# A change to a kernel

A Trainium2 kernel in raw Bass. Each change is traced through the code before it is run; then its result is given, and at the end why.

## The inputs

From the reference program:

~~~python
D_MODEL = 1024
BATCH = 1
SEQ = 512
DEPTH = 1
HEAD_DIM = 64
D_MIX = D_MODEL
A_HEADS = D_MIX // 2 // HEAD_DIM
A_KV = A_HEADS // 4
B_HEADS = D_MIX // 2 // HEAD_DIM
B_KV = B_HEADS // 4
D_A = A_HEADS * HEAD_DIM
D_B = B_HEADS * HEAD_DIM
KV_A = A_KV * HEAD_DIM
KV_B = B_KV * HEAD_DIM
N_HEADS_TOTAL = A_HEADS + B_HEADS
SWA_WINDOW = 128
ATTN_BLOCK = 128
CMP_LEN = 32
CMP_STRIDE = 16
CMP_HIDDEN = 256
SEL_LEN = 64
SEL_TOPK = 16
NSA_WINDOW = 512
NSA_Q_CHUNK = 32
N_NSA_BRANCHES = 3
N_BUCKETS = 32
MAX_DISTANCE = 128
FORCE_BONUS = 1e4
EPS = 1e-6
PROJ_SIZES = (D_A, KV_A, KV_A, D_A,
              D_B, KV_B, KV_B, KV_B, KV_B, KV_B, KV_B, D_B, B_HEADS * N_NSA_BRANCHES)
D_PROJ = sum(PROJ_SIZES)
DEPTH_2 = 2
GRID_W = 64
CTX_LEN = 256
N_MIXERS = 4
NORM_EPS = 1e-6
ROPE_THETA = 10000.0
BLOCK = 128
NEG_INF = -1e30
DIFF_HEADS = D_MODEL // (2 * HEAD_DIM)
DIFF_V_DIM = 2 * HEAD_DIM
DIFF_QK_WIDTH = 2 * DIFF_HEADS * HEAD_DIM
DIFF_V_WIDTH = DIFF_HEADS * DIFF_V_DIM
def setup_inputs(seed=0):
    out = dict(first_inputs(seed))
    for name, value in second_inputs(seed + 1).items():
        if name != "x":
            out[name + "_2"] = value
    return out
def setup_inputs(seed=0):
    import zlib
    import numpy as np
    out = dict(_drawn_inputs(seed))
    spreads = {}
    factors = {'b_ada': 8.0,
     'norm_gain': 5.069,
     'b_nsa_gate': 8.0,
     'q_gain_a': 8.0,
     'k_gain_a': 8.0,
     'sinks': 30.008,
     'q_gain_b': 8.0,
     'k_gain_cmp': 8.0,
     'k_gain_sel': 8.0,
     'k_gain_win': 8.0,
     'cmp_pos_k': 8.0,
     'w_cmp_k1': 4.762,
     'w_cmp_k2': 4.931,
     'rel_bias': 3.548,
     'diff_q_norm_2': 8.0,
     'diff_k_norm_2': 8.0,
     'diff_lam_q1_2': 64.0,
     'diff_lam_k1_2': 64.0,
     'diff_lam_q2_2': 8.0,
     'diff_lam_k2_2': 8.0,
     'diff_subln_2': 30.443,
     'norm2_2': 8.0}
    for name, (base, spread) in spreads.items():
        noise = np.random.default_rng([zlib.crc32(name.encode()), seed]).standard_normal(out[name].shape)
        drawn = base * np.exp(spread * noise) if base else spread * noise
        out[name] = jnp.asarray(drawn.astype(out[name].dtype))
    for name, factor in factors.items():
        out[name] = (out[name] * factor).astype(out[name].dtype)
    return out
~~~

## The kernel

This version passes the check below. Parts that the changes do not touch are left out, as marked.

~~~python
from contextlib import ExitStack
import numpy as np
import concourse.bass as bass
from concourse import mybir
F32 = mybir.dt.float32
F32R = mybir.dt.float32r
ALU = mybir.AluOpType
ACT = mybir.ActivationFunctionType
AX = mybir.AxisListType
P = 128
D = 1024
S = 512
CTX = 256
KEYS = S + CTX
KT = D // P
QT = S // P
HD = 64
FF = 2816
FT = FF // P
NC = (S - 32) // 16 + 1
NCP = 32
# ... lines 22 to 25 left out
LN_AND_EXP = 6
SILU = 18
QA, KA, VA, ZA, QB, KC, VC, KSEL, VSEL, KWIN, VWIN, ZB, GB = 0, 4, 5, 6, 10, 14, 15, 16, 17, 18, 19, 20, 24
NGATE = 24
V_BADA, V_C, V_C2, V_CC, V_NG, V_N1, V_N2, V_CONV = 0, 24, 32, 40, 48, 56, 72, 88
V_QA, V_KA, V_QB, V_KCMP, V_KSEL, V_KWIN, V_DQ, V_DK, V_SUB, V_LAM = 112, 113, 114, 115, 116, 117, 118, 119, 120, 121
V_ADAB, V_POSK, V_POSV = 128, 224, 240
C_ID, C_BLK, C_ONE, C_ROT, C_MASK, C_HOT, C_HEAD, C_COS, C_SIN = 0, 128, 256, 384, 512, 768, 1408, 1424, 1680
C_KEEP = 768
C_ALL = 1936
STAGES = [
    ("x_in", 1, 0, 8, 0, 0),
    ("mods1", 1, 0, 0, 4, 0),
# ... lines 39 to 48 stand in the diff
    ("att", 1, 12, 0, 36, 6),
    ("w_out2", 1, 4, 0, 0, 0),
    ("norm_c", 1, 0, 0, 1, 0),
# ... lines 52 to 79 left out
P_DIFF, P_UP = START["diff"][0], START["up0"][0]
def slot(p):
    return (p - P_DIFF + 2) % 4 if P_DIFF <= p < P_UP else p % 2
def previous(p):
    for q in range(p - 1, -1, -1):
        if slot(q) == slot(p):
# ... lines 86 to 91 stand in the diff
NEXT_TILES = [("K", 0), ("K", 1), ("K", 2), ("V", 0), ("V", 1), ("V", 2), ("Q", 0), ("Q", 1)]
TILES = [(g, k, a) for g in range(GROUPS) for k, a in (NEXT_TILES if g else FIRST_TILES)]
LEAD = 9
STEPS = LEAD + UNITS_D + 1
FILL_BANK = [2, 3, 4, 5, 6, 7, 2, 0] + [0] * 24
def block_of(n):
    g, kind, _ = TILES[n]
# ... lines 99 to 125 left out
ATT = [(j, qt, g, 0) for j in range(4) for qt in range(QT) for g in range(2)]
N_A = len(ATT)
# ... lines 128 to 138 left out
OUT_AT = 40
# ... lines 140 to 148 left out
PARTS = [("w_ada", 0, 2, False)] + [("ada_w_2", 0, q, q < 2) for q in range(6)] + [("ada_w_2", 1, q, False) for q in range(6)]
A_SLOTS = 3
def sums_before(n):
    return sum(16 if p[3] else 8 for p in PARTS[:n])
def sums_done(i):
    n, k = divmod(i, KT)
    return sums_before(n) + (2 * k + 2 if PARTS[n][3] else k + 1)
class At:
    def __init__(self, stage, i=0):
        self.g0, self.t0, self.u0, self.n0, self.pg, self.pt, self.pu, self.pn = START[stage]
# ... lines 159 to 166 stand in the diff
        return (self.t0 + t) // 2 + (self.pt // 2) * self.i
    def small(self, u):
        return self.u0 + u + self.pu * self.i
    def norm(self, n):
        return self.n0 + n + self.pn * self.i
def wait(eng, sem, value):
    if isinstance(value, int) and value <= 0:
        return
    eng.wait_ge(sem, value)
def hybrid_then_diff_conv(nc, ins, consts, dist_rows, dist_table, out):
    with ExitStack() as ctx:
        def sb(name, shape, dt=F32, stack=ctx):
            return stack.enter_context(nc.sbuf_tensor(name, shape, dt))
        def sem(name):
            return ctx.enter_context(nc.semaphore(name))
        H = sb("H", [P, KT, S])
        WS = sb("WS", [P, 2, 8, P])
        WH = sb("WH", [P, 2, 8, P], F32R)
        WL = sb("WL", [P, 2, 8, P], F32R)
        CN = sb("CN", [P, C_KEEP])
        VT = sb("VT", [P, 256])
        AW = sb("AW", [P, A_SLOTS, 1024])
        AA = sb("AA", [P, 2, 1024])
        SQ = sb("SQ", [P, 2, S])
        RAW = sb("RAW", [P, 2, S])
        LT = sb("LT", [P, S])
        RS = sb("RS", [P, 2, S])
        SS = sb("SS", [P, S])
        GN = sb("GN", [P, 8])
        CS = sb("CS", [P, 24])
        M1 = sb("M1", [P, 24])
# ... lines 198 to 200 left out
        EPSC = sb("EPSC", [P, 1])
        SM = sb("SM", [P, 64])
        MARK = sb("MARK", [1, 4])
        GBB = sb("GBB", [P, NGATE])
        SINK = sb("SINK", [P, 8])
        GD = sb("GD", [P, 2, HD])
        DS = sb("DS", [P, 116])
        IDENT, BLK, ONES, ROT = (CN[:, c:c + P] for c in (C_ID, C_BLK, C_ONE, C_ROT))
        one = ExitStack()
# ... lines 210 to 216 left out
        Y = sb("Y", [P, KT, S], F32, one)
        A1H = sb("A1H", [P, KT, S], F32R, one)
        A1L = sb("A1L", [P, KT, S], F32R, one)
        AC = sb("AC", [P, 1024], F32, one)
        KCN = sb("KCN", [P, 2, NCP], F32, one)
        VCP = sb("VCP", [NCP, 2, HD], F32, one)
        ON = sb("ON", [P, QT, P], F32, one)
        OC = sb("OC", [P, QT, 2, HD], F32, one)
        GT = sb("GT", [P, QT, NGATE], F32, one)
        GF = sb("GF", [NGATE, S], F32, one)
        with ExitStack() as compress:
            with ExitStack() as raw:
                KCR = sb("KCR", [P, 2, S], F32, raw)
            XBL = sb("XBL", [P, 2, 16, 2 * NC], F32R, compress)
# ... lines 231 to 239 stand in the diff
        PT = sb("PT", [P, 2, S], F32, one)
        QB_T = sb("QB_T", [P, 4, S], F32, one)
        TBB = sb("TBB", [P, 2, 2, S], F32, one)
        QA_T = sb("QA_T", [P, 4, S], F32, one)
        TBA = sb("TBA", [P, 8, 2 * P + 1], F32, one)
        VZ = sb("VZ", [P, S], F32, one)
# ... lines 246 to 249 left out
        two = ExitStack()
# ... lines 251 to 274 left out
        four = ExitStack()
# ... lines 276 to 285 left out
        PS = ctx.enter_context(nc.psum_tensor("PS", [P, 8, S], F32))
        SMALL = 7
        SIDE = 1
        OB = 7
        ROW = 2
        ROWS = 5
        FLAT = PS[:, :, :].rearrange("p b s -> p (b s)")
        const_in, x_in, vec_in, row_in, ctx_in, rope_in, extra_in = (sem(n) for n in (
            "const_in", "x_in", "vec_in", "row_in", "ctx_in", "rope_in", "extra_in"))
        vec_zero, eps_set = sem("vec_zero"), sem("eps_set")
        w_loaded = [sem(f"w_loaded{s}") for s in range(2)]
        w_hi, w_lo, w_used = sem("w_hi"), sem("w_lo"), sem("w_used")
        tile_done = sem("tile_done")
        acc_free = [sem(f"acc_free{b}") for b in range(2)]
        small_done, small_free = sem("small_done"), sem("small_free")
        sq_ready, raw_ready, rs_ready, nrm_out = sem("sq_ready"), sem("raw_ready"), sem("rs_ready"), sem("nrm_out")
        ada_loaded = [sem(f"ada_loaded{k}") for k in range(KT)]
        ada_used = sem("ada_used")
# ... lines 304 to 310 stand in the diff
        t2_in = [sem(f"t2_in{kv}") for kv in range(2)]
        xb_add, xb_hi, xb_lo, w2_in, cmp_sq, cmp_rs, cmp_out = (sem(n) for n in (
            "xb_add", "xb_hi", "xb_lo", "w2_in", "cmp_sq", "cmp_rs", "cmp_out"))
        gate_exp, gate_add, gate_out = sem("gate_exp"), sem("gate_add"), sem("gate_out")
        gate_turned, gate_in = sem("gate_turned"), sem("gate_in")
        cz_zero, zero_col, fill_free = (sem(n) for n in ("cz_zero", "zero_col", "fill_free"))
# ... lines 317 to 320 left out
        table_a, table_b = sem("table_a"), [sem(f"table_b{i}") for i in range(2)]
# ... lines 322 to 338 left out
        def passes(eng, stage):
            n = [it for name, it, *_ in STAGES if name == stage][0]
            for i in range(n):
                yield At(stage, i), not (stage == last_weights and i == n - 1)
        def one(tensor, i, f=1, o=0):
            if isinstance(i, int):
                return tensor[:, f * i + o, :]
            return tensor[:, bass.ds(f * i + o, 1), :].rearrange("p o c -> p (o c)")
        def view(t, *dims):
            return bass.AP(t.tensor, t.offset, [t.ap[0]] + [list(d) for d in dims])
        def weights(p):
            s = slot(p)
            return (WH[:, s, :, :], WL[:, s, :, :]) if s < 2 else (XH[:, s - 2, :, :], XL[:, s - 2, :, :])
# ... lines 352 to 367 left out
        def small(c, n=1):
            return DS[:, c:c + n]
        def loads_of(p):
            n = 0
            for q in range(p % 2, p + 1, 2):
                four = P_DIFF <= q < P_DIFF + 24 and (q - P_DIFF) // 2 % 3 != 1
# ... lines 374 to 380 stand in the diff
            return w.rearrange("(k p) n -> p k n", p=P)[:, :, c]
        def acc(a, t):
            return (a.t0 + t) % 2
        def wait_accs(eng, stage):
            a = At(stage)
            for t in range(2):
                eng.wait_ge(acc_free[(a.t0 + t) % 2], a.tile_round(t))
        def send(sp):
            wait_accs(sp, "end")
            sp.dma_start(out[0].rearrange("(t p) d -> p t d", p=P), OUT[:, :, :]).then_inc(out_sent, 16)
            sp.wait_ge(out_sent, 16)
# ... lines 392 to 427 left out
        def rows_in(eng, share):
            for v, src in small_rows()[share::2]:
# ... lines 430 to 434 left out
                eng.dma_start(dst, src).then_inc(vec_in, 16)
        @block.sync
        def _(sp):
            sp.dma_start(CN[:, :], consts[:, 0:C_KEEP]).then_inc(const_in, 16)
            sp.wait_ge(vec_zero, 1)
            rows_in(sp, 0)
            sp.dma_start(HOT[:, :], consts[0:34, C_HOT:C_HOT + 640]).then_inc(row_in, 16)
            sp.dma_start(RB[0:32, :], ins["rel_bias"]).then_inc(row_in, 16)
            sp.dma_start(RB[32:34, :], consts[32:34, C_HEAD:C_HEAD + 16]).then_inc(row_in, 16)
            w_ada = ins["w_ada"][0].rearrange("(k p) n -> k p n", p=P)
            for k in range(KT):
# ... lines 446 to 462 stand in the diff
                w = w_in.rearrange("(k p) n -> p k n", p=P)
# ... lines 464 to 482 stand in the diff
                    head_pair(a, i, QB * P + n * HD)
                else:
                    panel(a, i, columns(w_in, {"K1": KSEL, "V1": VSEL, "K2": KWIN, "V2": VWIN}[f"{kind}{n}"] * P))
            w = ins["w_out"][0].rearrange("(b g t d) n -> b g d t n", b=2, g=2, d=HD)
            for half in range(2):
                for c in range(4):
                    p = At("att").panel(8 + c) if half == 0 else At("w_out2").panel(c)
                    wait(sp, w_lo, p - 1)
                    stage = WS[:, p % 2, :, :].rearrange("p a b -> p (a b)").rearrange("p (k c) -> p k c", k=4)
                    for g in range(2):
                        sp.dma_start(stage[g * HD:(g + 1) * HD, :, :], w[half, g, :, :, 2 * P * c:2 * P * (c + 1)])\
                            .then_inc(w_loaded[p % 2], 16)
            w = ins["diff_w_qkv_2"][0].rearrange("(k p) n -> p k n", p=P)
            def staged(p, *parts):
                wait(sp, w_lo, p - 1)
                stage = WS[:, p % 2, :, :].rearrange("p a b -> p (a b)").rearrange("p (k c) -> p k c", k=4)
# ... lines 499 to 537 left out
        def _(pool):
            pool.memset(VEC[:, :, :], 0.0).then_inc(vec_zero, 1)
            pool.memset(EPSC[:, :], EPS).then_inc(eps_set, 1)
            pool.wait_ge(cs_ready, 1)
            pool.wait_ge(small_free, At("ada_a").small(0) + 1)
            pool.wait_ge(rows_out, 16)
            pool.memset(VCP[:, :, :], 0.0).then_inc(cz_zero, 1)
            pool.memset(KCN[:, :, :], 0.0).then_inc(cz_zero, 1)
            def load_part(i):
                n, k = divmod(i, KT)
                name, layer, q, _ = PARTS[n]
                if i >= A_SLOTS:
# ... lines 550 to 556 stand in the diff
                for g in range(2):
                    t2 = T2[:, kv, g, :]
# ... lines 559 to 567 stand in the diff
            mm, tp = pe.matmul, pe.transpose
            def take_panel(a, j):
                pe.wait_ge(w_lo, a.panel(j) + 1)
                return slot(a.panel(j))
            def take_acc(a, t):
                b = (a.t0 + t) % 2
                wait(pe, acc_free[b], a.tile_round(t))
                return b
            def small_bank(a):
                return PS[:, SIDE if a.stage == "att" else SMALL, :]
            def take_small(a, u):
                wait(pe, small_free, a.small(u))
                return small_bank(a)
            def product(out_ap, s, act_hi, act_lo, kts=KT, k0=0, start=True, stop=True):
                for k in range(kts):
                    mm(out_ap, WL[:, s, k, :], act_hi(k0 + k), start=start and k == 0, stop=False)
                    mm(out_ap, WH[:, s, k, :], act_lo(k0 + k), start=False, stop=False)
                    m = mm(out_ap, WH[:, s, k, :], act_hi(k0 + k), start=False, stop=stop and k == kts - 1)
                return m
            def tiles_of(t):
                return lambda k: t[:, k, :]
            def linear(a, j, t, hi, lo, ready=None, base=0):
                s, b = take_panel(a, j), take_acc(a, t)
                for k in range(KT):
                    if ready is not None:
                        pe.wait_ge(ready, base + k + 1)
                    mm(PS[:, b, :], WL[:, s, k, :], hi[:, k, 0:S], start=(k == 0), stop=False)
                    mm(PS[:, b, :], WH[:, s, k, :], lo[:, k, 0:S], start=False, stop=False)
                    m = mm(PS[:, b, :], WH[:, s, k, :], hi[:, k, 0:S], start=False, stop=(k == KT - 1))
                m.then_inc(w_used, 1)
# ... lines 598 to 618 left out
            def add_part(a, u, n):
                pe.wait_ge(part_sum, sums_before(n + 1))
                add_up(a, u, AA[:, n % 2, :])
# ... lines 622 to 648 left out
            def add_square(f):
                pe.wait_ge(h_sq, f + 1)
                m = mm(PS[:, SMALL, :], ONES, SQ[:, f % 2, :], start=(f == 0), stop=(f == KT - 1))
                m.then_inc(ss_add if f < KT - 1 else small_done, 1)
            for f in range(KT):
                turn_in(At("x_in"), f, XS, QT)
                if f:
                    add_square(f - 1)
            add_square(KT - 1)
            pe.wait_ge(ada_used, 8)
# ... lines 659 to 694 stand in the diff
                mm(PS[0:NGATE, b, :], WL[:, s, k, 0:NGATE], A1H[:, k, :], start=(k == 0), stop=False)
# ... lines 696 to 701 stand in the diff
                    m = tp(bank[:, t * P:(t + 1) * P], VZ[:, t * P:(t + 1) * P], IDENT)
# ... lines 703 to 720 stand in the diff
            att = At("att")
            def att_small(name):
# ... lines 723 to 725 left out
            def logits(v):
                pp, qt, g, x = ATT[v]
                k0, k1 = span(x, qt)
                if v >= ROWS:
                    pe.wait_ge(pt_out, v - ROWS + 1)
# ... lines 731 to 817 left out
            def fill_panel(v):
                f = v // 4
                if v % 4 == 3:
                    return
                if v % 4 == 0:
                    take_panel(att, f)
                    wait(pe, fill_free, f)
                s = slot(att.panel(f))
                for k in ((0, 1, 2), (3, 4, 5), (6, 7))[v % 4]:
                    mm(PS[:, 0, :], WL[:, s, k, :], A1H[:, k, :], start=(k == 0), stop=False)
                    mm(PS[:, 0, :], WH[:, s, k, :], A1L[:, k, :], start=False, stop=False)
                    m = mm(PS[:, 0, :], WH[:, s, k, :], A1H[:, k, :], start=False, stop=(k == KT - 1))
                if v % 4 == 2:
                    m.then_inc(w_used, 1)
# ... lines 832 to 841 left out
            def fill_out(v):
                t, o = divmod(v - OUT_AT, 7)
                if o not in OUT_STEPS:
                    return
                p = att.panel(8 + t // 2)
                if o == 0:
                    take_panel(att, 8 + t // 2)
                    pe.wait_ge(fill_free, 8 + t)
                m = mix_rows(0, p, t, [OUT_STEPS.index(o)])
                if o == OUT_STEPS[-1]:
                    m.then_inc(w_used if t % 2 else out_done, 1)
            pe.wait_ge(zero_col, 1)
# ... lines 854 to 856 left out
            for v in range(N_ATT):
                turn(v)
# ... lines 859 to 873 stand in the diff
            for q in range(4):
                for t in range(2):
                    for tt in range(2):
                        o, f = t * CTX + tt * P, 2 * q + t
                        m = tp(PS[:, 2 + q, o:o + P], XC[:, tt, f * P:(f + 1) * P], IDENT)
                m.then_inc(ctx_turned, 1)
            turn_pair(7)
            def out_part(t, ks):
                p = At("w_out2").panel(t // 2)
                pe.wait_ge(w_lo, p + 1)
# ... lines 884 to 1077 left out
            for a, _ in passes(pe, "conv_out"):
                if a.i == 1:
                    add_part(At("ada7"), 2, 12)
                for t in range(2):
                    linear(a, t, t, A4H, A4L, y_lo if t == 0 else None, 16)
            ffn(1, 40, 40)
            turn_out(pe, take_acc)
        @block.scalar
        def _(act):
            f = act.activation
# ... lines 1088 to 1107 stand in the diff
                act.wait_ge(acc_free[acc(a, t)], a.tile_round(t) + 1)
                act.wait_ge(ss_add, count - 2)
                f(SQ[:, t % 2, :], src, ACT.Square).then_inc(h_sq, 1)
            def root(a, u, out_ap, scale, done, cols):
                act.wait_ge(small_done, a.small(u) + 1)
                f(LT[:, 0:cols], PS[:, SIDE if a.stage == "att" else SMALL, 0:cols], ACT.Ln, bias=EPSC[:, 0:1], scale=scale).then_inc(small_free, 1)
                act.wait_ge(small_free, a.small(u) + 1)
                f(out_ap, LT[:, 0:cols], ACT.Exp, scale=-0.5).then_inc(done, 1)
            def load_set(which):
                act.add_instruction(mybir.InstLoadActFuncSet(
                    name=nc.get_next_instruction_name(), act_func_set_id=which))
# ... lines 1119 to 1143 left out
            for which, name in enumerate(("diff_q_norm_2", "diff_k_norm_2")):
                for half in range(2):
                    src, dst = ins[name][0], GD[:, which, 32 * half:32 * half + 32]
# ... lines 1147 to 1154 left out
            for k in range(KT):
# ... lines 1156 to 1159 left out
                f(SQ[:, k % 2, :], PS[:, b, :], ACT.Square).then_inc(h_sq, 1)
                f(H[:, k, :], PS[:, b, :], ACT.Copy).then_inc(acc_free[b], 1)
            a = At("mods1")
            act.wait_ge(small_free, a.small(3) + 1)
            act.dma_start(dist_rows, US[:, :]).then_inc(rows_out, 16)
            act.wait_ge(rows_out, 16)
            for head, at, n in ((0, 3 * P - 1, 2 * P), (8, P - 1, S)):
                act.dma_start(dist_table[head:head + 8, :, 0:n],
                              bass.AP(dist_rows.tensor, head * 640 + at, [[640, 8], [-1, P], [1, n]]))\
# ... lines 1169 to 1208 stand in the diff
                f(VP[:, x, :, :].rearrange("p t c -> p (t c)"), PS[:, bank, :], ACT.Copy).then_inc(small_free, 1)
# ... lines 1210 to 1242 stand in the diff
                k0, k1 = span(x, qt)
                n = k1 - k0 + (1 if x == 0 else 0)
                act.wait_ge(z_max, v + 1)
                f(ZP[:, v % 4, 0:n], ZP[:, v % 4, 0:n], ACT.Exp, bias=SM[:, 4 + v % 4:5 + v % 4],
                  scale=-1.0, accum_out=SM[:, 8 + v % 16:9 + v % 16]).then_inc(p_exp, 1)
            def take_turned(v):
# ... lines 1249 to 1253 left out
                f(PT[:, v % 2, 0:k1 - k0], PS[:, ROW + v % ROWS, 0:k1 - k0], ACT.Copy).then_inc(pt_out, 1)
# ... lines 1255 to 1449 left out
            for a, _ in passes(act, "conv_in"):
                for j in range(2):
# ... lines 1452 to 1455 left out
                    f(SQ[:, j, :], PS[:, b, :], ACT.Copy).then_inc(acc_free[b], 1)
# ... lines 1457 to 1462 left out
        @block.vector
        def _(dve):
            tt, ts, stt, copy = dve.tensor_tensor, dve.tensor_scalar, dve.scalar_tensor_tensor, dve.tensor_copy
# ... lines 1466 to 1476 stand in the diff
                dve.wait_ge(h_sq, count + 1)
                wait(dve, ss_add, count - 1)
                tt(SS[:, :], SS[:, :], SQ[:, t % 2, :], ALU.add).then_inc(ss_add, 1)
# ... lines 1480 to 1482 left out
            def add_pieces(first, end):
                for i in range(first, end):
                    n, k = divmod(i, KT)
                    name, _, _, with_context = PARTS[n]
                    before, src = sums_before(n), AW[:, i % A_SLOTS, :]
# ... lines 1488 to 1502 left out
            def take_part(a, u, v, dst, at, read):
                def cut(x, c, n):
                    return x[:, c:c + n] if isinstance(c, int) else x[:, bass.ds(c, n)]
                dve.wait_ge(small_done, a.small(u) + 1)
                bank = PS[:, SIDE if a.stage == "att" else SMALL, :]
                tt(cut(dst, at, 4), bank[:, 0:4], cut(VT, v, 4), ALU.add).then_inc(read, 1)
                tt(cut(dst, at + 4, 4), bank[:, 4:8], cut(VT, v + 4, 4), ALU.add).then_inc(small_free, 1)
# ... lines 1510 to 1566 left out
            dve.wait_ge(small_done, At("ada_a").small(0) + 1)
            tt(M1[:, 0:16], PS[:, SMALL, 0:16], VT[:, V_BADA:V_BADA + 16], ALU.add).then_inc(small_free, 1)
            split(At("kcvc"), 0)
            split(At("kcvc"), 1)
            dve.wait_ge(small_free, At("ada_a").small(0) + 1)
            layer_norm(0, H, A1H, A1L, slice(0, S), M1[:, 8:16], M1[:, 0:8], V_NG)
            a = At("kcvc")
            split(a, 2)
# ... lines 1575 to 1637 stand in the diff
            take_part(At("ada2"), 0, V_ADAB, M2, 0, part_read)
            take_part(At("ada2"), 1, V_ADAB, MC, 0, part_cread)
            att = At("att")
# ... lines 1641 to 1737 left out
            def att_small_taken(name):
# ... lines 1739 to 1746 left out
                elif name == "lam":
# ... lines 1748 to 1750 left out
                    ts(GN[:, G_LAM:G_LAM + 1], GN[:, 5:6], LAM_INIT, None, ALU.subtract).then_inc(lam_out, 1)
# ... lines 1752 to 1757 left out
            def first_residual(t):
                if t % 2:
                    dve.wait_ge(w_used, att.panel(8 + t // 2) + 1)
                else:
# ... lines 1762 to 1767 stand in the diff
                if v + 2 < N_ATT:
                    biased(v + 2)
                if v and v <= N_A and v % 8 == 0:
                    pair_weights(v // 8 - 1)
                    pair_scaled(v // 8 - 1)
                if v > N_A and v % 4 == 0:
# ... lines 1774 to 2082 left out
        for half in range(2):
# ... lines 2084 to 2100 left out
    arrays, ins = {}, {}
# ... lines 2102 to 2104 left out
        ins[name] = nc.dram_tensor(f"in_{name}", a.shape, mybir.dt.from_np(a.dtype), kind="ExternalInput").ap()
# ... lines 2106 to 2108 left out
    dist_table = nc.dram_tensor("distance_table", [16, P, S], F32, kind="Internal").ap()
# ... lines 2110 to 2113 left out
~~~

## The check

Each version is built for the chip and then run in the instruction-level simulator with its race detector on. The run must end, and the outputs must be finite and agree with the reference within bounds. A version can fail by a data race, a semaphore race, a deadlock, NaN or inf, wrong values, a read of memory that it has not written, or a refusal by the build. The simulator fills memory that was never written with NaN and refuses most reads of bytes that still belong to an earlier tile.

## Change 1, to the kernel above

~~~diff
--- before.py
+++ after.py
@@ -39,10 +39,8 @@
     ("norm_a", 1, 0, 0, 1, 0),
     ("ada_a", 1, 0, 0, 1, 0),
     ("kcvc", 1, 2, 2, 0, 0),
-    ("z", 2, 4, 4, 0, 0),
-    ("mlp", 1, 8, 4, 0, 0),
+    ("z", 1, 8, 8, 0, 0),
     ("ada_gate", 1, 0, 0, 1, 0),
-    ("cmp2", 1, 0, 0, 4, 0),
     ("gate", 1, 1, 1, 0, 0),
     ("kvq", 1, 6, 6, 6, 5),
     ("ada2", 1, 0, 0, 2, 0),
@@ -86,6 +84,11 @@
             return q
     return None
 TAKES = (9, 15, 19)
+Z_PIECES = (0, 1, 1, 1, 2, 2, 1, 1, 1)
+HIDDEN_AT = 3
+N_HIDDEN = 8
+def pieces_by(k):
+    return sum(Z_PIECES[:k])
 GROUPS = 4
 UNITS_D = 32
 FIRST_TILES = [("K", 2), ("V", 2), ("K", 0), ("K", 1), ("V", 0), ("V", 1), ("Q", 0), ("Q", 1)]
@@ -159,8 +162,6 @@
         self.i, self.stage = i, stage
     def first(self):
         return self.stage in AFTER_NORM and self.i == 0
-    def ahead(self, j):
-        return self.stage == "mlp" and 1 <= j <= 4
     def panel(self, j):
         return self.g0 + j + self.pg * self.i
     def tile_round(self, t):
@@ -231,9 +232,13 @@
             T2 = sb("T2", [P, 2, 2, S], F32, compress)
             XB = sb("XB", [P, 2, 16, 2, NC], F32, compress)
             XBH = sb("XBH", [P, 2, 16, 2 * NC], F32R, compress)
+            HS = sb("HS", [2 * NC, 2, 2 * P], F32, compress)
             HC = sb("HC", [P, 2, 2, 2 * NC], F32, compress)
             W2 = sb("W2", [P, 2, 2, P], F32, compress)
-            MW = sb("MW", [P, 4, 8, P], F32, compress)
+            CQ = sb("CQ", [P, 3, 2 * NC], F32, compress)
+            MW = sb("MW", [P, 4, 2 * P], F32, compress)
+            MH = sb("MH", [P, 4, 2 * P], F32R, compress)
+            ML = sb("ML", [P, 4, 2 * P], F32R, compress)
         KN = sb("KN", [P, 3, S], F32, one)
         VP = sb("VP", [P, 3, QT, P], F32, one)
         ZP = sb("ZP", [P, 4, S + 2], F32, one)
@@ -304,7 +309,9 @@
         part_in = [sem(f"part_in{s}") for s in range(A_SLOTS)]
         part_sum, part_read, part_cread = sem("part_sum"), sem("part_read"), sem("part_cread")
         cs_ready, gains, rows_out, table_in = sem("cs_ready"), sem("gains"), sem("rows_out"), sem("table_in")
-        ahead_in = sem("ahead_in")
+        m_loaded, m_hi, m_lo, m_used = (sem(n) for n in ("m_loaded", "m_hi", "m_lo", "m_used"))
+        hid_act, hid_turned, hid_in, cmp_k, cmp_v, cmp_raw, cmp_ln, cmp_sum, vc_in = (sem(n) for n in (
+            "hid_act", "hid_turned", "hid_in", "cmp_k", "cmp_v", "cmp_raw", "cmp_ln", "cmp_sum", "vc_in"))
         dist_out, half_done = sem("dist_out"), sem("half_done")
         h_sq, ss_zero, ss_add = sem("h_sq"), sem("ss_zero"), sem("ss_add")
         ln_rs, ln_scale, ln_t, ln_hi, ln_lo = (sem(n) for n in ("ln_rs", "ln_scale", "ln_t", "ln_hi", "ln_lo"))
@@ -374,7 +381,7 @@
                 kvq, att = At("kvq").g0, At("att").g0
                 two = (0 <= q - At("z").g0 < 8 or 2 <= q - kvq < 6 or q - att in (0, 5, 6, 7, 8, 9, 10, 11)
                        or 0 <= q - At("w_out2").g0 < 4)
-                n += 0 if At("mlp").g0 + 1 <= q <= At("mlp").g0 + 4 else 64 if four else 32 if two else 16
+                n += 64 if four else 32 if two else 16
             return n
         def columns(w, c, n=P):
             c = slice(c, c + n) if isinstance(c, int) else bass.ds(c, n)
@@ -446,17 +453,20 @@
                 sp.dma_start(AB[:, k, :], w_ada[k, :, 0:2 * D]).then_inc(ada_loaded[k], 16)
             def panel(a, j, src, kts=8, cols=P):
                 s = a.panel(j) % 2
-                between = 4 if a.stage == "mlp" and j in (5, 6) else 0
-                wait(sp, w_lo, a.panel(j) - 1 - between)
+                wait(sp, w_lo, a.panel(j) - 1)
                 sp.dma_start(WS[:, s, 0:kts, 0:cols], src).then_inc(w_loaded[s], 16)
             w_in = ins["w_in"][0]
             a = At("kcvc")
             panel(a, 0, columns(w_in, KC * P))
             panel(a, 1, columns(w_in, VC * P))
-            hidden = [columns(w[mh * D:(mh + 1) * D, :], ch * P) for w in (ins["w_cmp_k1"][0], ins["w_cmp_v1"][0])
-                      for ch in range(2) for mh in range(2)]
-            for j in range(1, 5):
-                sp.dma_start(MW[:, j - 1, :, :], hidden[j]).then_inc(ahead_in, 16)
+            for half in range(2):
+                sp.dma_start(W2[:, 0, :, half * HD:(half + 1) * HD],
+                             ins["w_cmp_k2"][0].rearrange("(c p) d -> p c d", p=P)).then_inc(w2_in, 16)
+            sp.dma_start(W2[:, 1, :, 0:HD], ins["w_cmp_v2"][0].rearrange("(c p) d -> p c d", p=P)).then_inc(w2_in, 16)
+            def hidden_in(q):
+                w = ins[("w_cmp_k1", "w_cmp_v1")[q // 4]][0][4 * P * (q % 4):4 * P * (q % 4 + 1), :]
+                wait(sp, m_lo, q)
+                sp.dma_start(MW[:, :, :], w.rearrange("(k p) n -> p k n", p=P)).then_inc(m_loaded, 16)
             def head_pair(a, j, c):
                 p = a.panel(j)
                 wait(sp, w_lo, p - 1)
@@ -464,19 +474,23 @@
                 for g in range(2):
                     sp.dma_start(WS[:, p % 2, :, g * HD:(g + 1) * HD], w[:, :, c + 256 * g:c + 256 * g + HD])\
                         .then_inc(w_loaded[p % 2], 16)
-            for a, _ in passes(sp, "z"):
-                for j in range(4):
-                    head_pair(a, j, (ZB if a.i else ZA) * P + j * HD)
-            a = At("mlp")
-            for j in (0, 5, 6, 7):
-                panel(a, j, hidden[j])
+            a = At("z")
+            for j in range(8):
+                head_pair(a, j, (ZB if j >= 4 else ZA) * P + j % 4 * HD)
+                if j >= 5:
+                    hidden_in(j - 5)
             a = At("gate")
             panel(a, 0, columns(w_in, GB * P, NGATE), 8, NGATE)
+            hidden_in(3)
             a = At("kvq")
             panel(a, 0, columns(w_in, KA * P))
+            hidden_in(4)
             panel(a, 1, columns(w_in, VA * P))
+            hidden_in(5)
             for j in range(4):
                 head_pair(a, 2 + j, QA * P + j * HD)
+                if j < 2:
+                    hidden_in(6 + j)
             a = At("att")
             for i, (kind, n) in enumerate(FILLS):
                 if kind == "Q":
@@ -550,7 +564,8 @@
                     pool.wait_ge(part_sum, sums_done(i - A_SLOTS))
                 w = ins[name][layer].rearrange("(k p) n -> k p n", p=P)
                 pool.dma_start(AW[:, i % A_SLOTS, :], w[k, :, q * D:(q + 1) * D]).then_inc(part_in[i % A_SLOTS], 16)
-            for i in range(8):
+            pool.wait_ge(w_lo, At("z").panel(1) + 1)
+            for i in range(A_SLOTS):
                 load_part(i)
             for kv in range(2):
                 pool.wait_ge(t2_in[kv], 64)
@@ -559,9 +574,7 @@
                     src = bass.AP(t2.tensor, t2.offset, [t2.ap[0], [2, 16], [16, NC]])
                     pos = VT[:, V_POSK + 16 * kv:V_POSK + 16 * kv + 16].rearrange("p (m o) -> p m o", o=1)
                     pool.tensor_tensor(XB[:, kv, :, g, :], src, pos.to_broadcast([P, 16, NC]), ALU.add).then_inc(xb_add, 1)
-            for i in range(8, 12):
-                load_part(i)
-            for i in range(12, KT * len(PARTS)):
+            for i in range(A_SLOTS, KT * len(PARTS)):
                 load_part(i)
         @block.tensor
         def _(pe):
@@ -659,36 +672,44 @@
             add_up(At("ada_a"), 0, AA[:, :, :].rearrange("p a n -> p (a n)"), 16)
             a = At("kcvc")
             linear_pair(a, A1H, A1L, 0)
-            for a, _ in passes(pe, "z"):
-                for t in range(4):
-                    linear(a, t, t, A1H, A1L)
-            a = At("mlp")
-            for kv in range(2):
-                pe.wait_ge(xb_lo, kv + 1)
+            def hidden_part(q):
+                kv, quarter = divmod(q, 4)
+                if quarter == 0:
+                    pe.wait_ge(xb_lo, kv + 1)
+                pe.wait_ge(m_lo, q + 1)
+                o = PS[0:2 * NC, 2 + kv, 0:2 * P]
+                for i in range(4):
+                    n = 4 * quarter + i
+                    mm(o, XBH[:, kv, n, :], ML[:, i, :], start=(n == 0), stop=False)
+                    mm(o, XBL[:, kv, n, :], MH[:, i, :], start=False, stop=False)
+                    m = mm(o, XBH[:, kv, n, :], MH[:, i, :], start=False, stop=(n == 15))
+                m.then_inc(m_used, 1)
+            def turn_hidden():
+                pe.wait_ge(hid_act, 2)
+                for kv in range(2):
+                    for ch in range(2):
+                        c = (2 * kv + ch) * 2 * NC
+                        m = tp(PS[:, 5, c:c + 2 * NC], HS[:, kv, ch * P:(ch + 1) * P], IDENT[0:2 * NC, 0:2 * NC])
+                m.then_inc(hid_turned, 1)
+            def compressed_keys():
+                pe.wait_ge(hid_in, 1)
+                pe.wait_ge(w2_in, 16 * 3)
                 for ch in range(2):
-                    b = take_acc(a, kv * 2 + ch)
-                    for mh in range(2):
-                        s = take_panel(a, kv * 4 + ch * 2 + mh)
-                        product(PS[:, b, 0:2 * NC], s, lambda m: XBH[:, kv, m, :], lambda m: XBL[:, kv, m, :],
-                                8, 8 * mh, mh == 0, mh == 1).then_inc(w_used, 1)
-            add_part(At("ada_gate"), 0, 0)
-            a = At("cmp2")
-            for t in (2, 3):
-                pe.wait_ge(acc_free[(At("mlp").t0 + t) % 2], At("mlp").tile_round(t) + 1)
-            pe.wait_ge(w2_in, 16 * 3)
-            take_small(a, 0)
-            for ch in range(2):
-                m = mm(PS[:, SMALL, 0:2 * NC], W2[:, 0, ch, :], HC[:, 0, ch, :], start=(ch == 0), stop=(ch == 1))
-            m.then_inc(small_done, 1)
-            pe.wait_ge(cmp_sq, 1)
-            take_small(a, 1)
-            mm(PS[:, SMALL, 0:2 * NC], BLK, SQ[:, 0, 0:2 * NC], start=True, stop=True).then_inc(small_done, 1)
-            for g in range(2):
-                take_small(a, 2 + g)
-                for ch in range(2):
-                    m = mm(PS[0:NC, SMALL, 0:HD], HC[:, 1, ch, g * NC:(g + 1) * NC], W2[:, 1, ch, 0:HD],
-                           start=(ch == 0), stop=(ch == 1))
-                m.then_inc(small_done, 1)
+                    m = mm(PS[:, 6, 0:2 * NC], W2[:, 0, ch, :], HC[:, 0, ch, :], start=(ch == 0), stop=(ch == 1))
+                m.then_inc(cmp_k, 1)
+                for g in range(2):
+                    for ch in range(2):
+                        m = mm(PS[0:NC, 2, g * HD:(g + 1) * HD], HC[:, 1, ch, g * NC:(g + 1) * NC], W2[:, 1, ch, 0:HD],
+                               start=(ch == 0), stop=(ch == 1))
+                m.then_inc(cmp_v, 1)
+            def compressed_sum():
+                pe.wait_ge(cmp_sq, 1)
+                mm(PS[:, 3, 0:2 * NC], BLK, CQ[:, 0, :], start=True, stop=True).then_inc(cmp_sum, 1)
+            a = At("z")
+            for t in range(8):
+                linear(a, t, t, A1H, A1L)
+                if t >= HIDDEN_AT:
+                    hidden_part(t - HIDDEN_AT)
             a = At("gate")
             s, b = take_panel(a, 0), take_acc(a, 0)
             for k in range(KT):
@@ -696,6 +717,7 @@
                 mm(PS[0:NGATE, b, :], WH[:, s, k, 0:NGATE], A1L[:, k, :], start=False, stop=False)
                 m = mm(PS[0:NGATE, b, :], WH[:, s, k, 0:NGATE], A1H[:, k, :], start=False, stop=(k == KT - 1))
             m.then_inc(w_used, 1)
+            hidden_part(5)
             def turn_values(a, u):
                 bank = take_small(a, u)
                 for t in range(QT):
@@ -703,18 +725,26 @@
                 m.then_inc(small_done, 1)
             a = At("kvq")
             linear(a, 0, 0, A1H, A1L)
-            pe.wait_ge(acc_free[At("gate").t0 % 2], At("gate").tile_round(0) + 1)
+            hidden_part(6)
+            pe.wait_ge(acc_free[acc(At("gate"), 0)], At("gate").tile_round(0) + 1)
             for t in range(QT):
-                m = tp(PS[:, 2, t * NGATE:(t + 1) * NGATE], GF[:, t * P:(t + 1) * P], IDENT[0:NGATE, 0:NGATE])
+                m = tp(PS[:, 4, t * NGATE:(t + 1) * NGATE], GF[:, t * P:(t + 1) * P], IDENT[0:NGATE, 0:NGATE])
             m.then_inc(gate_turned, 1)
+            add_part(At("ada_gate"), 0, 0)
             linear(a, 1, 1, A1H, A1L)
+            hidden_part(7)
             head_sum(a, 0, 0)
             linear(a, 2, 2, A1H, A1L)
             pe.wait_ge(acc_free[acc(a, 1)], a.tile_round(1) + 1)
             turn_values(a, 1)
+            turn_hidden()
             for j in range(1, 4):
                 linear(a, 2 + j, 2 + j, A1H, A1L)
                 head_sum(a, 1 + j, j)
+                if j == 1:
+                    compressed_keys()
+                if j == 2:
+                    compressed_sum()
             head_sum(a, 5, 4)
             add_part(At("ada2"), 0, 1)
             add_context(At("ada2"), 1, 1)
@@ -859,15 +889,15 @@
                 if v % 2 and v + 3 < N_ATT:
                     logits(v + 3)
                     logits(v + 4)
+                if v < N_A:
+                    fill_panel(v)
+                if OUT_AT <= v:
+                    fill_out(v)
                 if v:
                     weigh(v - 1)
                 for name in ATT_SMALLS:
                     if SMALL_AT[name] == v:
                         att_small_work(name)
-                if v < N_A:
-                    fill_panel(v)
-                if OUT_AT <= v:
-                    fill_out(v)
             weigh(N_ATT - 1)
             pe.wait_ge(ctx_in, 16)
             pe.wait_ge(pt_out, N_ATT)
@@ -1088,20 +1118,14 @@
             def split(a, j, more=True):
                 if not more:
                     return
-                if a.ahead(j):
-                    act.wait_ge(ahead_in, 64)
-                    split_panel(a.panel(j), MW[:, j - 1, :, :])
-                else:
-                    split_panel(a.panel(j))
-            def split_panel(p, src=None):
-                if src is None:
-                    act.wait_ge(w_loaded[p % 2], loads_of(p))
-                    src = WS[:, p % 2, :, :]
+                split_panel(a.panel(j))
+            def split_panel(p):
+                act.wait_ge(w_loaded[p % 2], loads_of(p))
                 if previous(p) is None and p >= P_DIFF:
                     act.wait_ge(y_lo, 8)
                 elif previous(p) is not None:
                     act.wait_ge(w_used, previous(p) + 1)
-                f(weights(p)[0], src, ACT.Copy).then_inc(w_hi, 1)
+                f(weights(p)[0], WS[:, p % 2, :, :], ACT.Copy).then_inc(w_hi, 1)
             def panel_done(a, j):
                 act.wait_ge(w_used, a.panel(j) + 1)
             def squares(a, t, count, src):
@@ -1169,40 +1193,41 @@
                     .then_inc(dist_out, 16)
             load_set(LN_AND_EXP)
             layer_norm("norm_a", 0, A1H, slice(0, S), M1, first_panels=At("kcvc"))
+            def split_hidden(q):
+                act.wait_ge(m_loaded, 16 * (q + 1))
+                wait(act, m_used, q)
+                f(MH[:, :, :], MW[:, :, :], ACT.Copy).then_inc(m_hi, 1)
+            def hidden_out(kv):
+                act.wait_ge(m_used, 4 * kv + 4)
+                f(HS[:, kv, :], PS[0:2 * NC, 2 + kv, 0:2 * P], ACT.Silu).then_inc(hid_act, 1)
+            def split_blocks(kv):
+                act.wait_ge(xb_add, 2 * (kv + 1))
+                f(XBH[:, kv, :, :], XB[:, kv, :, :, :].rearrange("p m g n -> p m (g n)"), ACT.Copy).then_inc(xb_hi, 1)
             a = At("kcvc")
             split(a, 2)
+            split(At("z"), 1)
             for kv in range(2):
                 act.wait_ge(acc_free[acc(a, kv)], a.tile_round(kv) + 1)
                 for g in range(2):
                     h = slice(g * HD, (g + 1) * HD)
                     act.dma_start(T2[0:HD, kv, g, :], KCR[h, kv, :]).then_inc(t2_in[kv], 16)
                     act.dma_start(T2[HD:P, kv, g, 0:S - 1], KCR[h, kv, 1:S]).then_inc(t2_in[kv], 16)
-            for half in range(2):
-                act.dma_start(W2[:, 0, :, half * HD:(half + 1) * HD],
-                              ins["w_cmp_k2"][0].rearrange("(c p) d -> p c d", p=P)).then_inc(w2_in, 16)
-            act.dma_start(W2[:, 1, :, 0:HD], ins["w_cmp_v2"][0].rearrange("(c p) d -> p c d", p=P)).then_inc(w2_in, 16)
             load_set(SILU)
-            for a, _ in passes(act, "z"):
-                for t in range(4):
+            a = At("z")
+            for t in range(8):
+                if t:
                     split(a, t + 1)
-                    panel_done(a, t)
-                    f(one(Y, a.i, 4, t), PS[:, acc(a, t), :], ACT.Silu).then_inc(acc_free[acc(a, t)], 1)
-            for kv in range(2):
-                act.wait_ge(xb_add, 2 * (kv + 1))
-                f(XBH[:, kv, :, :], XB[:, kv, :, :, :].rearrange("p m g n -> p m (g n)"), ACT.Copy).then_inc(xb_hi, 1)
-            a = At("mlp")
-            for t in range(4):
-                split(a, 2 * t + 1)
-                split(a, 2 * t + 2)
-                panel_done(a, 2 * t + 1)
-                f(HC[:, t // 2, t % 2, :], PS[:, acc(a, t), 0:2 * NC], ACT.Silu).then_inc(acc_free[acc(a, t)], 1)
-            load_set(LN_AND_EXP)
-            a = At("cmp2")
-            act.wait_ge(small_done, a.small(0) + 1)
-            f(SQ[:, 0, 0:2 * NC], PS[:, SMALL, 0:2 * NC], ACT.Square).then_inc(cmp_sq, 1)
-            root(a, 1, RS[:, 0, 0:2 * NC], 1.0 / HD, cmp_rs, 2 * NC)
+                if t >= HIDDEN_AT:
+                    split_hidden(t - HIDDEN_AT)
+                if t == 7:
+                    hidden_out(0)
+                panel_done(a, t)
+                f(Y[:, t, :], PS[:, acc(a, t), :], ACT.Silu).then_inc(acc_free[acc(a, t)], 1)
+                if t in (2, 3):
+                    split_blocks(t - 2)
             a = At("gate")
             split(a, 1)
+            split_hidden(5)
             def place_values(a, u, x):
                 act.wait_ge(small_done, a.small(u) + 1)
                 bank = SIDE if a.stage == "att" else SMALL
@@ -1210,33 +1235,50 @@
             def stage_values(a, t):
                 panel_done(a, t)
                 f(VZ[:, :], PS[:, acc(a, t), :], ACT.Copy).then_inc(acc_free[acc(a, t)], 1)
-            act.wait_ge(dist_out, 32)
-            act.wait_ge(small_done, At("cmp2").small(3) + 1)
-            act.dma_start(TBA[:, :, 0:2 * P], dist_table[0:8, :, 0:2 * P].rearrange("h p n -> p h n")).then_inc(table_a, 16)
             def load_table(j):
                 act.dma_start(TBB[:, j % 2, :, :],
                               bass.AP(dist_table.tensor, dist_table.offset + (8 + j) * P * S, [[S, P], [4 * P * S, 2], [1, S]]))\
                     .then_inc(table_b[j % 2], 16)
-            load_table(0)
-            load_table(1)
             a = At("kvq")
             split(a, 1)
+            split_hidden(6)
             panel_done(a, 0)
             head_square(a, 0, PS[:, acc(a, 0), :])
+            split(a, 2)
+            split_hidden(7)
+            stage_values(a, 1)
+            split(a, 3)
+            hidden_out(1)
+            load_set(LN_AND_EXP)
             act.wait_ge(gate_in, 1)
             f(GT[:, :, :], GT[:, :, :], ACT.Exp, scale=-1.0).then_inc(gate_exp, 1)
-            split(a, 2)
-            stage_values(a, 1)
+            act.wait_ge(dist_out, 32)
+            act.dma_start(TBA[:, :, 0:2 * P], dist_table[0:8, :, 0:2 * P].rearrange("h p n -> p h n")).then_inc(table_a, 16)
             head_root(a, 0, 0)
             for j in range(4):
-                split(a, 3 + j)
+                if j:
+                    split(a, 3 + j)
                 if j == 1:
                     place_values(a, 1, 0)
+                    act.wait_ge(hid_turned, 1)
+                    f(HC[:, :, :, :].rearrange("p k c n -> p (k c n)"), PS[:, 5, 0:8 * NC], ACT.Copy).then_inc(hid_in, 1)
+                if j == 2:
+                    act.wait_ge(cmp_k, 1)
+                    f(CQ[:, 0, :], PS[:, 6, 0:2 * NC], ACT.Square).then_inc(cmp_sq, 1)
+                if j == 3:
+                    act.wait_ge(cmp_sum, 1)
+                    f(CQ[:, 0, :], PS[:, 3, 0:2 * NC], ACT.Ln, bias=EPSC[:, 0:1], scale=1.0 / HD).then_inc(cmp_ln, 1)
+                    act.wait_ge(cmp_ln, 1)
+                    f(CQ[:, 2, :], CQ[:, 0, :], ACT.Exp, scale=-0.5).then_inc(cmp_rs, 1)
                 panel_done(a, 2 + j)
                 head_square(a, 1 + j, PS[:, acc(a, 2 + j), :])
                 if j:
                     head_root(a, 1 + j, j)
             head_root(a, 5, 4)
+            act.wait_ge(cmp_out, 1)
+            act.wait_ge(cmp_v, 1)
+            load_table(0)
+            load_table(1)
             att = At("att")
             def exponent(v):
                 pp, qt, g, x = ATT[v]
@@ -1466,11 +1508,11 @@
             def split(a, j, more=True):
                 if not more:
                     return
-                split_panel(a.panel(j), MW[:, j - 1, :, :] if a.ahead(j) else None)
-            def split_panel(p, src=None):
+                split_panel(a.panel(j))
+            def split_panel(p):
                 dve.wait_ge(w_hi, p + 1)
                 hi, lo = weights(p)
-                tt(lo, WS[:, p % 2, :, :] if src is None else src, hi.bitcast(F32), ALU.subtract).then_inc(w_lo, 1)
+                tt(lo, WS[:, p % 2, :, :], hi.bitcast(F32), ALU.subtract).then_inc(w_lo, 1)
             def panel_done(a, j):
                 dve.wait_ge(w_used, a.panel(j) + 1)
             def add_squares(t, count):
@@ -1575,63 +1617,72 @@
             for kv in range(2):
                 panel_done(a, kv)
                 copy(KCR[:, kv, :], PS[:, acc(a, kv), :]).then_inc(acc_free[acc(a, kv)], 1)
-            for a, _ in passes(dve, "z"):
-                for j in range(4):
-                    split(a, j + 1)
-                    add_pieces(2 * j, 2 * j + 2) if a.i == 0 else add_pieces(8 + j, 9 + j)
-            dve.wait_ge(xb_add, 4)
-            for kv in range(2):
+            def split_hidden(q):
+                dve.wait_ge(m_hi, q + 1)
+                tt(ML[:, :, :], MW[:, :, :], MH[:, :, :].bitcast(F32), ALU.subtract).then_inc(m_lo, 1)
+            def split_blocks(kv):
                 dve.wait_ge(xb_hi, kv + 1)
+                dve.wait_ge(t2_in[1], 64)
                 tt(XBL[:, kv, :, :], XB[:, kv, :, :, :].rearrange("p m g n -> p m (g n)"),
                    XBH[:, kv, :, :].bitcast(F32), ALU.subtract).then_inc(xb_lo, 1)
-            a = At("mlp")
+            a = At("z")
             for j in range(8):
                 split(a, j + 1)
-            take_part(At("ada_gate"), 0, V_BADA + 16, M1, 16, part_read)
-            a = At("cmp2")
-            dve.wait_ge(cmp_sq, 1)
-            ts(RAW[:, 0, 0:2 * NC], PS[:, SMALL, 0:2 * NC], VT[:, V_KCMP:V_KCMP + 1], None, ALU.mult).then_inc(small_free, 1)
-            dve.wait_ge(cmp_rs, 1)
-            dve.wait_ge(small_free, a.small(0) + 1)
-            dve.wait_ge(cz_zero, 2)
-            tt(KCN[:, :, 0:NC], RAW[:, 0, 0:2 * NC].rearrange("p (g n) -> p g n", g=2),
-               RS[:, 0, 0:2 * NC].rearrange("p (g n) -> p g n", g=2), ALU.mult).then_inc(cmp_out, 1)
-            for g in range(2):
-                dve.wait_ge(small_done, a.small(2 + g) + 1)
-                copy(VCP[0:NC, g, :], PS[0:NC, SMALL, 0:HD]).then_inc(small_free, 1)
+                if j >= HIDDEN_AT:
+                    split_hidden(j - HIDDEN_AT)
+                if j in (3, 4):
+                    split_blocks(j - 3)
+                add_pieces(pieces_by(j), pieces_by(j + 1))
             a = At("gate")
             split(a, 1)
+            split_hidden(5)
+            add_pieces(pieces_by(8), pieces_by(9))
             panel_done(a, 0)
             copy(GF[:, :], PS[0:NGATE, acc(a, 0), :]).then_inc(acc_free[acc(a, 0)], 1)
-            dve.wait_ge(extra_in, 96)
-            dve.wait_ge(small_free, At("cmp2").small(3) + 1)
-            copy(view(TBA[:, 0, 2 * P:], [2 * P + 1, 8], [1, 1]), view(SINK[:, :], [1, 8], [1, 1])).then_inc(gains, 1)
             a = At("kvq")
             split(a, 1)
-            dve.wait_ge(gate_turned, 1)
-            tt(GT[:, :, :], PS[:, 2, 0:QT * NGATE].rearrange("p (t n) -> p t n", t=QT),
-               GBB[:, :].rearrange("p (o n) -> p o n", o=1).to_broadcast([P, QT, NGATE]), ALU.add).then_inc(gate_in, 1)
-            dve.memset(PS[:, ROW:ROW + ROWS, 2 * P:2 * P + 1], 0.0).then_inc(zero_col, 1)
+            split_hidden(6)
             def head_raw(a, n, t, gain):
                 b = acc(a, t)
                 take_raw(a, n, PS[:, b, :], gain, acc_free[b])
             def head_norm(a, n, t, dst):
                 norm(a, n, dst, (acc_free[acc(a, t)], a.tile_round(t) + 1))
             qa, qb = GN[:, G_QA:G_QA + 1], GN[:, G_QB:G_QB + 1]
+            dve.wait_ge(gains, 4)
             head_raw(a, 0, 0, VT[:, V_KA:V_KA + 1])
             split(a, 2)
-            add_pieces(12, 13)
-            head_norm(a, 0, 0, KN[:, 0, :])
+            split_hidden(7)
+            dve.wait_ge(extra_in, 96)
+            dve.wait_ge(gate_turned, 1)
+            tt(GT[:, :, :], PS[:, 4, 0:QT * NGATE].rearrange("p (t n) -> p t n", t=QT),
+               GBB[:, :].rearrange("p (o n) -> p o n", o=1).to_broadcast([P, QT, NGATE]), ALU.add).then_inc(gate_in, 1)
+            take_part(At("ada_gate"), 0, V_BADA + 16, M1, 16, part_read)
+            add_pieces(10, 12)
+            split(a, 3)
             dve.wait_ge(gate_exp, 1)
             ts(GT[:, :, :], GT[:, :, :], 1.0, None, ALU.add).then_inc(gate_add, 1)
             dve.wait_ge(gate_add, 1)
             dve.reciprocal(GT[:, :, :], GT[:, :, :]).then_inc(gate_out, 1)
-            dve.wait_ge(gains, 5)
-            split(a, 3)
+            add_pieces(12, 13)
+            head_norm(a, 0, 0, KN[:, 0, :])
+            dve.wait_ge(m_used, N_HIDDEN)
+            copy(view(TBA[:, 0, 2 * P:], [2 * P + 1, 8], [1, 1]), view(SINK[:, :], [1, 8], [1, 1])).then_inc(gains, 1)
             head_raw(a, 1, 2, qa)
             for j in range(1, 4):
                 split(a, 3 + j)
                 add_pieces(12 + j, 13 + j)
+                if j == 2:
+                    dve.wait_ge(cmp_sq, 1)
+                    ts(CQ[:, 1, :], PS[:, 6, 0:2 * NC], VT[:, V_KCMP:V_KCMP + 1], None, ALU.mult).then_inc(cmp_raw, 1)
+                    dve.wait_ge(cmp_v, 1)
+                    dve.wait_ge(cz_zero, 2)
+                    copy(VCP[0:NC, :, :].rearrange("n g d -> n (g d)"), PS[0:NC, 2, 0:2 * HD]).then_inc(vc_in, 1)
+                if j == 3:
+                    dve.wait_ge(cmp_rs, 1)
+                    dve.wait_ge(cmp_raw, 1)
+                    tt(KCN[:, :, 0:NC], CQ[:, 1, :].rearrange("p (g n) -> p g n", g=2),
+                       CQ[:, 2, :].rearrange("p (g n) -> p g n", g=2), ALU.mult).then_inc(cmp_out, 1)
+                    dve.memset(PS[:, ROW:ROW + ROWS, 2 * P:2 * P + 1], 0.0).then_inc(zero_col, 1)
                 head_raw(a, 1 + j, 2 + j, qa)
                 head_norm(a, j, 1 + j, QA_T[:, j - 1, :])
             head_norm(a, 4, 5, QA_T[:, 3, :])
@@ -1762,6 +1813,7 @@
                     dve.wait_ge(out_done, t // 2 + 1)
                 stt(H[:, t, :], PS[:, 0, :], M1[:, 16 + t:17 + t], H[:, t, :], ALU.mult, ALU.add).then_inc(fill_free, 1)
             dve.wait_ge(gate_out, 1)
+            dve.wait_ge(gains, 5)
             biased(0)
             biased(1)
             for v in range(N_ATT):
~~~

### Trace

1. Hunks in diff order.
 - STAGES: `z` becomes one pass of 8 panels and 8 tiles; `mlp` (8 panels, 4 tiles) and `cmp2` (4 smalls) go.
 - `Z_PIECES`, `HIDDEN_AT`, `pieces_by` are new; `ahead` goes.
 - SBUF: HS, CQ, MH, ML are new, MW shrinks. `m_*`, `hid_*`, `cmp_*`, `vc_in` replace `ahead_in`.
 - `loads_of` drops the mlp case.
 - SP: W2 loads move here; `hidden_in(q)` goes between panels.
 - Pool: waits for `w_lo`, loads 3 pieces, adds blocks, then loads the rest.
 - PE: `hidden_part` (banks 2, 3), `turn_hidden` (5), `compressed_keys` (6, 2), `compressed_sum` (3); gates turn into bank 4; in att, fills come before `weigh`.
 - ACT: `split_hidden`, `hidden_out`, `split_blocks`, moved table loads.
 - DVE: the same splits, compressed outputs, moved `zero_col`, `gains` 4 then 5.

2. Numbering. kcvc has panels 0, 1; z has 2..9; gate 10; kvq 11..16. Removing 8 panels and 4 tiles keeps parity. `0 <= q - At("z").g0 < 8` counts 32 for each z panel, matching the two DMAs of `head_pair`. ACT splits panel 3 early, then `if t: split(a, t + 1)` gives 4..10, gate gives 11, kvq gives 12, 13, 14, then 15, 16 and the next. DVE has the same sequence. No panel is skipped or doubled.

3. Space, offsets from the compress base. NC = 31. XBL 0..7936 (over KCR 0..4096), T2 ..16128, XB ..24064, XBH ..32000, HS ..34048, HC ..35040, W2 ..37088, CQ ..37832, MW 37856..41952, MH ..46048, ML ..50144. The old end was 51424, so the peak falls. The overlay is KN 0..6144, VP ..12288, ZP ..20512, PT ..24608, QB_T ..32800, TBB ..40992, QA_T ..49184, TBA ..57408.

4. Does the early SP load of W2 hit an earlier owner? W2 at 35040 lies inside the old MW (35040..51424), which SP filled at the same point of its queue without another wait. The new bytes are a subset.

5. XBL over KCR. `split_blocks(0)` writes XBL 0..3968, over both KCR halves. `xb_hi` 1 follows `xb_add` 2, which follows `t2_in[0]` 64; the other half is covered by `dve.wait_ge(t2_in[1], 64)`. Without that line this would race; it is there.

6. MW, MH, ML cycle. q=0: load, no wait; ACT copies after `m_loaded` 16; DVE subtracts after `m_hi` 1; PE after `m_lo` 1. q=1: SP waits `m_lo` 1, so both MW readers are done; ACT waits `m_used` 1 before rewriting MH; DVE waits `m_hi` 2, which carries `m_used` 1 for ML. q=7: 128, 7, 8, 8. Each DMA is issued only after the earlier count was consumed, so no wait mixes two DMAs.

7. Deadlock over z. SP `head_pair` j=5 (p=7) needs `w_lo` 6, reached at DVE j=2; then `hidden_in(0)`. DVE j=3 splits panel 6 (loaded), then needs `m_hi` 1 from ACT t=3 and `xb_hi` 1 from the end of ACT t=2. ACT t=2 needs `xb_add` 2; Pool needs `w_lo` 4 (DVE j=0) and `t2_in[0]`, nothing later. PE t=3 needs `w_lo` 6, then `xb_lo` 1 and `m_lo` 1. j=7: `hidden_in(4)` needs `w_lo` 10 before it through kvq panel 0, given at DVE j=6, and `m_lo` 4, also j=6. The chain advances.

8. Pieces. `pieces_by` runs 0,0,1,2,3,5,7,8,9,10. Pieces 0..2 are in the first three loads. Piece 3 at DVE j=4 is loaded after Pool's adds, which need no DVE step after j=0. Then `add_pieces(10, 12)`, (12, 13) and 13..15: every piece once. Part 0 is complete at j=6, before `add_part(At("ada_gate"), 0, 0)`.

9. Gate and kvq. `hidden_in(5)` follows `w_lo` 11 (DVE j=7); `hidden_in(6)` follows `w_lo` 12 and `m_lo` 6; `hidden_in(7)` follows `w_lo` 13 and `m_lo` 7. DVE `split_hidden(6)` precedes `head_raw`, so PE `hidden_part(6)` runs. `linear(a, 1)` needs `w_lo` 13, given. DVE `split(a, 3)` waits on ACT, which waits on PE panel 12 only. ACT then waits `m_used` 8 and `gate_in`, both earlier on their engines. `gate_exp` closes with `split(a, 3)` already issued on ACT.

10. Compressed math. `o` is [62, 256] with n = 4·quarter + i over 16 blocks, start only at n=0 in a bank of its own, so the open group survives linears in banks 0 and 1. The transposes fill 4·62 = 248 columns of bank 5, in HC's order. `compressed_keys` rewrites bank 2 after `hid_act` 2. The two g groups there run one after the other; the second clears bits, not data, as the Trainium skill's PSUM page states.

11. Bank sharing. Bank 6: ACT squares, DVE waits `cmp_sq`. Bank 3: ACT Ln after `cmp_sum`, where `cmp_sum` follows all hidden matmuls. CQ[:, 0] is overwritten only after PE read it (`cmp_sum`). `zero_col` touches banks 2..6: bank 5 was read before `hid_in`, 3 before `cmp_rs`, 6 before `cmp_sq` and by DVE itself, 4 and 2 by DVE. PE next writes them after `pe.wait_ge(zero_col, 1)`.

12. Overlay writes. TBA's DMA over ML's tail follows `hidden_out(1)` with `m_used` 8. KN 0 over XBL follows the root of `head_sum(a, 0, 0)`, issued after `hidden_part(7)`; matmuls complete in program order by the Trainium skill's TensorE page. VP 0 follows `turn_values`, later still. QA_T over MH and ML follows `dve.wait_ge(m_used, N_HIDDEN)`. TBB over HS, HC, W2, CQ, MW follows `cmp_out` and `cmp_v`.

13. Lost waits. `gains` 5 used to stand before kvq heads; GN reads now have `gains` 4, and the SINK copy has `gains` 5 before `biased(0)`. VCP's `vc_in` has no printed waiter, yet the copy precedes `cmp_out` on DVE, a strict FIFO engine; the attention readers' waits are omitted. The SINK column at TBA byte 1024 is outside the DMA's 0:256.

14. ACT sets. Under SILU run Copy, Silu and one Square (`head_square(a, 0, ...)`). The Trainium skill lists cheap functions as filler in every set and does not name Square there; LN_AND_EXP returns before Exp and Ln.

15. Attention reorder. `fill_panel(v)` now precedes `weigh(v - 1)`. Its waits are `w_lo` and `fill_free` f, whose previous fill ended at v = 4f − 2. A cycle would need DVE or ACT to hold that split or that `fill_free` count behind `weigh(v - 1)`; those lines are omitted. Fill uses bank 0, small work bank 1, so no bank clash appears.

16. Weighing. No printed line yields a fault. The riskiest new access is XBL over KCR, closed by `dve.wait_ge(t2_in[1], 64)`; next is TBB over the compression buffers, closed by `cmp_out` and `cmp_v`. The remaining doubt is the attention reorder against unseen loops. The version is expected to pass.

Verdict before the run: it passes the check (chance of passing: 79 in 100).

### Result

The version passed the check. It also gave the right result on a Trainium2 chip.

## Why change 1 passed

A near version failed with a data race:

~~~text
RaceCondition: Single-core race (core 0)
WRITE(XBL) without proper synchronization with prior op READ(KCR) that updates t2_in1 to 16, but this WRITE only waited on t2_in1 >= 0. The prior op is SDMA packets on HWDGE queue of Activation (qActDynamicHW) engines 0,1,2,3,4,5,6,7,8,9,10,11,12,13,14,15 (#26 on engine 0).
Prior Instruction I-10431 : ACT DMACopy wait:S[acc_free1]>=5 out=[dt.float32@T2_set+1024:[[2048, 64], [1, 512]]] in=[dt.float32@KCR_set+512:[[1024, 64], [1, 512]]] queue=qActDynamicHW mode=Copy oob_is_err=True cce_op=AluOpType.bypass single_packet=False ant_dge_precooked=False  update:S[t2_in1]+=16
[cut]
~~~

From that version to this one:

~~~diff
--- before.py
+++ after.py
@@ -1623,4 +1623,5 @@
             def split_blocks(kv):
                 dve.wait_ge(xb_hi, kv + 1)
+                dve.wait_ge(t2_in[1], 64)
                 tt(XBL[:, kv, :, :], XB[:, kv, :, :, :].rearrange("p m g n -> p m (g n)"),
                    XBH[:, kv, :, :].bitcast(F32), ALU.subtract).then_inc(xb_lo, 1)
~~~

The easiest place to break is the overlay of `XBL` on `KCR`. `KCR` holds 4096 bytes per partition. `XBL[:, 0]` fills 3968 bytes from the same base, so it crosses both 2048-byte halves of `KCR`. ACT's DMAs into `T2` read those halves: `t2_in[0]` counts the first, `t2_in[1]` the second.

Before the change, `dve.wait_ge(xb_add, 4)` stood ahead of both `XBL` writes. Pool reaches 4 only after `pool.wait_ge(t2_in[kv], 64)` for both values. The change splits that work into `split_blocks(kv)`. For kv = 0, `xb_hi` 1 implies `xb_add` 2, which implies only `t2_in[0]` 64. The added `dve.wait_ge(t2_in[1], 64)` covers the second half: four DMAs of 16 each.

The near version lacks only that line. Its message names the pair: WRITE(XBL) against READ(KCR) by I-10431, whose source is `KCR_set+512`, the second half, with the wait on `t2_in1` at 0. The rule comes from the DMA skill page, and the message agrees: the full completion count shows that a DMA has finished with its bytes, here the source it reads. The overlay itself comes from the code.

The trace in hindsight. The forecast was right. Step 5 decided it: it found that `XBL[:, 0]` crosses both `KCR` halves, that `xb_add` 2 covers one, and that the new wait covers the other.

Two side remarks are false. Step 3, "so the peak falls": the compress end falls from 51424 to 50144, but in the overlay printed after it `TBA` already ends at 57408, and `VZ` after it at 59456. Step 13, "`gains` 5 used to stand before kvq heads": it stood after `head_raw` and `head_norm` of head 0, before `head_raw(a, 1, 2, qa)`.

Step 13 leaned on FIFO issue and omitted readers for `VCP`, step 14 on an unlisted Square in the set, and step 15 on omitted loops. The passing simulator and chip runs show no failure from these.

To carry over. When a loop over overlaid SBUF is split into per-index calls with narrower waits, work out in bytes which old halves each write crosses, and order the write after the completion of every DMA that reads them, as the full count of `t2_in[1]` does here.
